# A change to a kernel

A Trainium2 kernel in raw Bass. Each change is traced through the code before it is run; then its result is given, and at the end why.

## The inputs

From the reference program:

~~~python
D_MODEL = 1024
BATCH = 1
SEQ = 512
DEPTH = 1
CHUNK = 64
HEAD_DIM = 64
N_HEADS_A = 8
N_HEADS_B = 8
WIDTH_A = N_HEADS_A * HEAD_DIM
WIDTH_B = N_HEADS_B * HEAD_DIM
Q_BLOCK = 128
LEFT_CHUNKS = 8
BAND_CHUNKS = LEFT_CHUNKS + 1
BAND = BAND_CHUNKS * CHUNK
REL_CLIP = 128
N_REL = 2 * REL_CLIP + 1
D_FF = 2816
EPS = 1e-6
N_MOD = 9
FORGET_BIAS_CENTER = 3.0
NEG_INF = -1e30
IN_SIZES = (WIDTH_A, WIDTH_A, WIDTH_A, N_HEADS_A, WIDTH_B, WIDTH_B, WIDTH_B, D_MODEL, D_MODEL)
IN_COLS = sum(IN_SIZES)
kernel_name = "hybrid_fox_chunkrel_macaron_block"
_drawn_inputs = setup_inputs
def setup_inputs(seed: int = 0) -> dict:
    key = jax.random.key(seed)
    ks = jax.random.split(key, 24)
    nrm = lambda k, shape, s: jax.random.normal(k, shape, jnp.float32) * s
    L, D = DEPTH, D_MODEL
    return {
        "x": nrm(ks[0], (BATCH, SEQ, D), 1.0),
        "c": nrm(ks[1], (BATCH, D), 1.0),
        "ada_w": nrm(ks[2], (L, D, N_MOD * D), 0.5 * D ** -0.5),
        "ada_b": nrm(ks[3], (L, N_MOD * D), 0.02),
        "norm_ffn1": 1.0 + nrm(ks[4], (L, D), 0.05),
        "ffn1_w_gate": nrm(ks[5], (L, D, D_FF), D ** -0.5),
        "ffn1_w_up": nrm(ks[6], (L, D, D_FF), D ** -0.5),
        "ffn1_w_down": nrm(ks[7], (L, D_FF, D), D_FF ** -0.5),
        "norm_mix": 1.0 + nrm(ks[8], (L, D), 0.05),
        "mix_w_in": nrm(ks[9], (L, D, IN_COLS), D ** -0.5),
        "forget_b": FORGET_BIAS_CENTER + nrm(ks[10], (L, N_HEADS_A), 0.1),
        "branch_gate_b": nrm(ks[11], (L, 2 * D), 0.02),
        "rel_bias": nrm(ks[12], (L, N_HEADS_B, N_REL), 0.5),
        "branch_w_a": nrm(ks[13], (L, WIDTH_A, D), WIDTH_A ** -0.5),
        "branch_w_b": nrm(ks[14], (L, WIDTH_B, D), WIDTH_B ** -0.5),
        "mix_w_out": nrm(ks[15], (L, D, D), D ** -0.5),
        "norm_ffn2": 1.0 + nrm(ks[16], (L, D), 0.05),
        "ffn2_w_gate": nrm(ks[17], (L, D, D_FF), D ** -0.5),
        "ffn2_w_up": nrm(ks[18], (L, D, D_FF), D ** -0.5),
        "ffn2_w_down": nrm(ks[19], (L, D_FF, D), D_FF ** -0.5),
        "final_norm": 1.0 + nrm(ks[20], (D,), 0.05),
    }
def setup_inputs(seed=0):
    import zlib
    import numpy as np
    out = dict(_drawn_inputs(seed))
    spreads = {}
    factors = {'ada_b': 4.029,
     'norm_ffn1': 7.643,
     'norm_mix': 8.0,
     'forget_b': 64.0,
     'branch_gate_b': 50.826,
     'rel_bias': 5.314,
     'norm_ffn2': 7.763}
    for name, (base, spread) in spreads.items():
        noise = np.random.default_rng([zlib.crc32(name.encode()), seed]).standard_normal(out[name].shape)
        drawn = base * np.exp(spread * noise) if base else spread * noise
        out[name] = __import__('jax').numpy.asarray(drawn.astype(out[name].dtype))
    for name, factor in factors.items():
        out[name] = (out[name] * factor).astype(out[name].dtype)
    return out
~~~

## The kernel

This version passes the check below. Parts that the changes do not touch are left out, as marked.

~~~python
from contextlib import ExitStack
import concourse.bass as bass
from concourse import mybir
ALU = mybir.AluOpType
ACT = mybir.ActivationFunctionType
F32 = mybir.dt.float32
F32R = mybir.dt.float32r
BF16 = mybir.dt.bfloat16
ds = bass.ds
P = 128
EPS = 1e-6
NEG_INF = -1e30
BIG = 3.0e38
def hybrid_block(nc, x, c, ada_w, ada_b, norm_ffn1, ffn1_w_gate, ffn1_w_up, ffn1_w_down,
                 norm_mix, mix_w_in, forget_b, branch_gate_b, rel_bias, branch_w_a, branch_w_b,
                 mix_w_out, norm_ffn2, ffn2_w_gate, ffn2_w_up, ffn2_w_down, final_norm, out):
    _, SEQ, D = x.shape
    DT = D // P
    TT = SEQ // P
    FF = ffn1_w_gate.shape[2]
    FT = FF // P
# ... lines 22 to 29 left out
    UT = 8
    FREE = 2
    START = 1
    Y_START = START + 2
    assert SEQ == 512 and DT == 8 and FT == 22 and WA == WB == 512 and REL_CLIP == 128
    PARTS = [(0, 8), (8, 8), (16, 6)]
    U_GU1 = 0
    U_DN1 = U_GU1 + 2 * FT
    U_FA = U_DN1 + 3 * DT
# ... lines 39 to 44 left out
    U_DN2 = U_GU2 + 2 * FT
    U_END = U_DN2 + 3 * DT
# ... lines 47 to 49 left out
    OFF_G = 3 * WA + HA + 3 * WB
    QKV_OFF = (OFF_A, OFF_B)
    ORDER = (1, 0)
# ... lines 53 to 59 left out
    C_NF = C_GB + 2 * DT
# ... lines 61 to 64 left out
    ADA0, ADA1, ADA2 = 4, FT // 2 - 1, DT // 2
# ... lines 66 to 69 left out
    N_FIRST = 4
    DUMMIES = 44
# ... lines 72 to 78 stand in the diff
        def sb(name, shape, dt=F32, stack=None):
            if stack is None:
                return ctx.enter_context(nc.sbuf_tensor(name, shape, dt, side="right", align_bytes=128 if shape[-1] >= P else 32))
            return stack.enter_context(nc.sbuf_tensor(name, shape, dt, align_bytes=128 if shape[-1] >= P else 32))
        def sem(name):
            return ctx.enter_context(nc.semaphore(name))
        xT = sb("xT", [P, DT, SEQ])
        hH = sb("hH", [P, DT, SEQ], F32R)
        hL = sb("hL", [P, DT, SEQ], F32R)
# ... lines 88 to 90 left out
        ident = sb("ident", [P, P])
        ones = sb("ones", [P, P])
# ... lines 93 to 95 left out
        prm = sb("prm", [P, P])
# ... lines 97 to 104 left out
        nrm = sb("nrm", [P, 5, TT])
        tmp = sb("tmp", [P, 2, SEQ])
        work = sb("work", [P, 2 * SEQ])
        ssqa = work[:, 0:SEQ]
# ... lines 109 to 123 left out
            actH = sb("actH", [P, FT, SEQ], F32R, stack=in_ffn)
# ... lines 125 to 158 left out
        modrow = tmp[0:1, 0, :]
        modrows = prm_in[0:ADA1 * AC // P, :]
# ... lines 161 to 167 stand in the diff
        B_DOWN = (6, 5)
        B_OUT = ((1, 2, 3), (5, 6, 5))
        B_V = 4
        B_IDLE = 3
        B_LAST = 3
# ... lines 173 to 179 stand in the diff
        rels_d = nc.dram_tensor("rels_d", [HB, 16, SEQ + 8], F32, kind="Internal").ap()
        relx_d = nc.dram_tensor("relx_d", [HB, SEQ + P], F32, kind="Internal").ap()
# ... lines 182 to 218 left out
        newton = sem("newton")
# ... lines 220 to 224 left out
        ssq_ps = sem("ssq_ps")
        silu_done = [[sem(f"silu{n}_{j}") for j in range(2)] for n in range(2)]
        prod_done = [[sem(f"prod{n}_{j}") for j in range(2)] for n in range(2)]
        actH_done = [sem(f"actH_done{n}") for n in range(2)]
        actL_done = [sem(f"actL_done{n}") for n in range(2)]
# ... lines 230 to 238 stand in the diff
        fa_act = sem("fa_act")
        negF_done = sem("negF_done")
# ... lines 241 to 273 left out
        xg_done = sem("xg_done")
        yt_done = [sem(f"yt_done{e}") for e in range(2)]
        y_ready = [sem(f"y_ready{e}") for e in range(2)]
        out_sent = sem("out_sent")
# ... lines 278 to 287 left out
        def pair_of(t, k):
            return t[:, k:k + 2, :].rearrange("p a b -> p (a b)")
        def regular(u):
# ... lines 291 to 300 stand in the diff
            s = (base + k) % 2
# ... lines 302 to 325 left out
        def sp_pairs(sp, br):
            offs = QKV_OFF[ORDER[br]]
            with sp.Fori(0, PAIRS // 2) as i:
                for pp in range(2):
                    for k in range(5):
                        if k < 3:
                            cols = ds(i * 2 * P + offs[k] + pp * P, P)
                        else:
                            cols = ds(i * 4 * P + OFF_G + ORDER[br] * D + (2 * pp + k - 3) * P, P)
# ... lines 335 to 340 left out
        def load_first_block(eng, b):
            for q in range(2):
                for m in range(2):
                    cols = slice(m * D + b * (AC // 2), m * D + (b + 1) * (AC // 2))
# ... lines 345 to 349 left out
        def _(sp):
# ... lines 351 to 358 left out
            def load_first_unit(u):
                r, _, _, landed_in = first_slot(u)
                sp.dma_start(r[:, :].rearrange("p (k n) -> p k n", k=UT),
                             tiles_of((ffn1_w_gate, ffn1_w_up)[u % 2], slice(u // 2 * P, (u // 2 + 1) * P))).then_inc(landed_in, 16)
# ... lines 363 to 369 left out
            for k in range(2):
                sp.wait_ge(lo_done, k + 1 + FREE)
                sp.dma_start(raw[k][:, :].rearrange("p (k n) -> p k n", k=UT),
                             tiles_of((ffn1_w_gate, ffn1_w_up)[k], slice(2 * P, 3 * P))).then_inc(raw_in[k], 16)
# ... lines 374 to 379 left out
            with sp.Fori(0, DT // 2) as i:
                for k in range(2):
                    sp_load(sp, U_OUT, 2, i, k, tiles_of(mix_w_out, ds(i * 2 * P + k * P, P)))
# ... lines 383 to 391 stand in the diff
            pool.wait_ge(consts_v, 3)
            nc.gpsimd.affine_select(out=ident[:, :], in_=ident[:, :], compare_op=ALU.not_equal, fill=1.0, base=0,
                                    pattern=[[-1, P]], channel_multiplier=1).then_inc(ident_made, 1)
            def first_rows(b):
                pool.wait_ge(adas_in[b][0], 32)
                nc.gpsimd.tensor_scalar(adasp[:, b, :], adas[:, b, 0, :], csilu[:, 0:1], None, ALU.mult).then_inc(adasp_step, 1)
                for k in range(1, ROWS_P):
                    scaled = sqx[:, 0:AC] if k % 2 else sqx[:, AC:]
                    pool.wait_ge(adasp_step, (b * ROWS_P + k) * 2 - 1 - b)
                    nc.gpsimd.tensor_scalar(scaled, adas[:, b, k, :], csilu[:, k:k + 1], None, ALU.mult).then_inc(adasp_step, 1)
# ... lines 402 to 426 left out
            def biases_a(i):
# ... lines 428 to 434 left out
                for t in T_ORDER:
                    own = biasA[:, :, T_OFF[t] + P * t:T_OFF[t] + P * (t + 1)]
                    nc.gpsimd.affine_select(out=own, in_=own, compare_op=ALU.is_ge, fill=NEG_INF, base=0,
# ... lines 438 to 444 stand in the diff
                    for b in range(ADA0):
# ... lines 446 to 459 left out
                if n == 2:
                    pool.wait_ge(unit_done, U_FA)
# ... lines 462 to 468 left out
                    pool.wait_ge(unit_done, U_FA + 3)
# ... lines 470 to 475 left out
        def _(act):
            def wait_apart(s, v):
                act.wait_ge(s, v)
            def prep(base, stride, i, k, n=UT):
                u = base + k
                if u >= U_END:
                    return
                s = u % 2
                act.wait_ge(raw_in[s], landed(base, stride, i, k))
                if u >= 2:
                    act.wait_ge(unit_done, u - 1 + i * stride)
                nc.scalar.activation(wH[s][:, :n * P], raw[s][:, :n * P], ACT.Copy).then_inc(hi_done, 1)
# ... lines 488 to 493 left out
            def prep_home(u, units):
                act.wait_ge(raw_in[u % 2], landed(u, 0, 0, 0))
                act.wait_ge(unit_done, units)
                nc.scalar.activation(home(u)[0], raw[u % 2][:, :], ACT.Copy).then_inc(hi_done, 1)
# ... lines 498 to 510 left out
            def half_square(m, d, e, nth):
                act.wait_ge(xh_done[m], nth)
                nc.scalar.activation(tmp[:, d % 2, HALF[e]], xT[:, d, HALF[e]], ACT.Square).then_inc(sqh_done[m], 1)
            def gate_up(n, u0, ada):
# ... lines 515 to 518 left out
                def hi(i, j):
                    wait_apart(prod_done[n][j], i + 1 + START)
                    nc.scalar.activation(actH[:, ds(i * 2 + j, 1), :], pr[:, j:j + 1, :], ACT.Copy).then_inc(actH_done[n], 1)
# ... lines 522 to 529 left out
                with act.Fori(1, FT // 2) as i:
                    for k in range(4):
                        if ada and k == 3:
                            act.wait_ge(ada_step, i * DT)
                            nc.scalar.activation(adacH[:, :], adac[:, :], ACT.Copy).then_inc(ada_hi, 1)
# ... lines 535 to 539 left out
            def squares(m, j, i):
                act.wait_ge(ssqa_done[m], i * 2 + j + START)
                wait_apart(x_done[m][j], i + 1 + START)
                nc.scalar.activation(tmp[:, j:j + 1, :], xT[:, ds(i * 2 + j, 1), :], ACT.Square).then_inc(sq_done[m], 1)
# ... lines 544 to 551 stand in the diff
                                t = ds(i * 2 + k // 3, 1)
                                nc.scalar.activation(xg[:, t, :], xT[:, t, :], ACT.Copy,
# ... lines 554 to 574 stand in the diff
                act.wait_ge(ada_step, DT * (ADA1 + ADA2))
                prep_home(U_FA + 2, 0)
                half_high(1, 0, range(2, 4))
                half_square(0, DT - 1, 1, 2)
                act.wait_ge(unit_done, U_FA)
                half_high(1, 0, range(4, 6))
                prep_home(U_FA + 3, U_FA)
                half_high(1, 0, range(6, DT))
                half_high(1, 1, range(DT))
            def to_ffn():
# ... lines 585 to 590 left out
                act.wait_ge(ssqa_done[1], 4 + START)
                half_square(1, 5, 0, 1)
                act.wait_ge(ssqa_done[1], 5 + START)
# ... lines 594 to 607 left out
            def forget_exp():
                act.wait_ge(fa_act, 1)
                nc.scalar.activation(fgate[:, 1, :], fgate[:, 0, :], ACT.Exp, scale=-1.0).then_inc(fa_act, 1)
            def forget_logs():
# ... lines 612 to 614 left out
                nc.scalar.activation(fgate[:, 4, :], fgate[:, 2, :], ACT.Exp, scale=-1.0).then_inc(fa_act, 1)
            def pairs(br):
                u0 = U_MIX[br]
                def body(i, first=False):
                    for pp in range(2):
# ... lines 620 to 622 left out
                        for k, dst, sc in ((0, qHH, SCALE), (1, kHL, 1.0)):
# ... lines 624 to 627 left out
                            for other in range(2 - k):
                                for h in range(2):
                                    nc.scalar.activation(dst[head_rows(h ^ other), h, :], bank[head_rows(h), k, :], ACT.Copy,
                                                         scale=sc).then_inc(qhi, 1)
# ... lines 632 to 687 left out
            def branch(br):
# ... lines 689 to 692 left out
                with act.Fori(0, DT // 4) as i:
                    for k in range(2):
                        prep(U_BR[br], 2, i, k + 2)
                        if br == 1:
                            for e in range(2):
                                t = ds(i * 4 + 2 * k + e, 1)
                                wait_apart(yadd_done, i * 4 + (2 * k + e + 1))
                                nc.scalar.activation(hH[:, t, :], ymix[:, t, :], ACT.Copy).then_inc(yhi, 1)
# ... lines 701 to 711 left out
            for d in range(DT):
                act.wait_ge(xt_psum, d + 1)
                nc.scalar.activation(xT[:, d, :], bank[:, XT_BANK[d % 4], :], ACT.Copy).then_inc(xt_done, 1)
            act.wait_ge(prm_T, 1)
            nc.scalar.activation(prm[:, :N_PRM], bank[:, 0, :N_PRM], ACT.Copy).then_inc(prm_done, 1)
            for u in range(2):
                first_prep(u, 0)
# ... lines 719 to 725 stand in the diff
            nc.scalar.activation(fgate[:, 3, :], bank[0:HA, B_FA, :], ACT.Relu, bias=nfb[:, :], scale=-1.0).then_inc(d_free[0], 1)
            pairs(0)
# ... lines 728 to 730 left out
            with act.Fori(0, DT // 2 - 2) as i:
                for k in range(2):
                    prep(U_OUT, 2, i, k + 2)
                    squares(1, k, i)
# ... lines 735 to 745 stand in the diff
            def wait_apart(s, v, at):
                dve.wait_ge(s, v)
                V.memset(at, 0.0)
            def prep(base, stride, i, k, n=UT):
                u = base + k
                if u >= U_END:
                    return
                s = u % 2
                dve.wait_ge(hi_done, u + 1 + i * stride)
                V.tensor_tensor(wL[s][:, :n * P], raw[s][:, :n * P], f32(wH[s][:, :n * P]), ALU.subtract).then_inc(lo_done, 1)
# ... lines 756 to 775 left out
            def mean_squares(q, ts):
                if q == 0:
                    dve.wait_ge(ssq_x, TT)
                    src = ssq0[:, ts]
                else:
                    dve.wait_ge(ssq_ps, q)
                    src = bank[:, B_SSQ, ts]
                V.tensor_scalar(nrm[:, 0, ts], src, 1.0 / D, EPS, ALU.mult, ALU.add).then_inc(ms_done, 1)
            def rstd(q, ts):
                dve.wait_ge(pow_done, q + 1)
                V.scalar_tensor_tensor(out=nrm[:, 2, ts], in0=nrm[:, 1, ts], scalar=-0.5, in1=nrm[:, 1, ts],
                                       op0=ALU.mult, op1=ALU.mult).then_inc(newton, 1)
                dve.wait_ge(newton, 3 * q + 1)
                V.tensor_tensor(nrm[:, 3, ts], nrm[:, 2, ts], nrm[:, 0, ts], ALU.mult).then_inc(newton, 1)
                dve.wait_ge(newton, 3 * q + 2)
                V.scalar_tensor_tensor(out=nrm[:, 4, ts], in0=nrm[:, 3, ts], scalar=1.5, in1=nrm[:, 1, ts],
                                       op0=ALU.add, op1=ALU.mult).then_inc(newton, 1)
                dve.wait_ge(newton, 3 * q + 3)
# ... lines 794 to 831 left out
            def half_residual(m, d, e, units, b):
                dve.wait_ge(half_done[m] if e == 0 else unit_done, units)
                V.scalar_tensor_tensor(out=xT[:, d, HALF[e]], in0=bank[:, b, HALF[e]], scalar=gres[:, m, d:d + 1],
                                       in1=xT[:, d, HALF[e]], op0=ALU.mult, op1=ALU.add).then_inc(xh_done[m], 1)
# ... lines 836 to 848 left out
            def prep_home(u, n=UT):
                dve.wait_ge(hi_done, u + 1)
                h, l = home(u)
                V.tensor_tensor(l[:, :n * P], raw[u % 2][:, :n * P], f32(h[:, :n * P]), ALU.subtract).then_inc(lo_done, 1)
# ... lines 853 to 895 left out
            def gate_up(n, u0, ada):
# ... lines 897 to 905 left out
                def body(i):
                    for k in range(4):
                        j = k // 2
                        if ada and k == 3:
                            dve.wait_ge(ada_hi, i)
                            V.tensor_tensor(adacL[:, :], adac[:, :], f32(adacH[:, :]), ALU.subtract).then_inc(ada_lo, 1)
                        if k % 2:
                            product(i, j)
                        prep(u0, 4, i, k + 2)
                        if k % 2:
                            lo(i, j)
                        if ada and k < 3:
                            ada_rows(-1, i, (range(4), range(4, 7), range(7, 8))[k], AC,
                                     adac[:, :].rearrange("p (a n) -> p a n", a=1))
                        if ada and k == 3:
                            ada_row(i)
# ... lines 922 to 933 left out
            def residual(m, j, i, b, u):
                dve.wait_ge(unit_done, u)
                V.scalar_tensor_tensor(out=xT[:, ds(i * 2 + j, 1), :], in0=bank[:, b:b + 1, :],
                                       scalar=gres[:, m, ds(i * 2 + j, 1)], in1=xT[:, ds(i * 2 + j, 1), :],
                                       op0=ALU.mult, op1=ALU.add).then_inc(x_done[m][j], 1)
            def add_squares(m, j, i):
                if isinstance(i, int) and 2 * i + j == DT - 1:
                    return
                dve.wait_ge(sq_done[m], i * 2 + j + 1)
                dve.wait_ge(ssqa_done[m], i * 2 + j + START)
                V.tensor_tensor(ssqa[:, :], ssqa[:, :], tmp[:, j, :], ALU.add).then_inc(ssqa_done[m], 1)
            def down(n, m, u0, ada):
                def columns():
                    c0, c1 = ADA0 * AC // P, (ADA0 + ADA1) * AC // P
                    dve.wait_ge(ada_sum, ADA1 + 1)
                    V.tensor_tensor(mod[:, c0:c1], bank[:, B_ADA, 0:c1 - c0], prm[:, C_AB + c0:C_AB + c1], ALU.add).then_inc(mod_done, 1)
                    dve.wait_ge(mod_done, ADA1 + 1 + START)
                    V.tensor_scalar(gres[:, 0, :], mod[:, M_G[0]:M_G[0] + DT], 0.5, None, ALU.mult).then_inc(cols_done, 1)
# ... lines 952 to 954 left out
                def body(i):
                    for k in range(6):
                        if ada and isinstance(i, int) and i == 0 and k == 2:
# ... lines 958 to 965 stand in the diff
                            ada_rows(ADA1, i, range(4 * (k // 2), 4 * (k // 2) + 4), AC2, adac2[:, ds(i, 1), :])
                if ada:
# ... lines 968 to 989 stand in the diff
                prep_home(U_FA + 1)
# ... lines 991 to 993 left out
                prep_home(U_FA + 2)
# ... lines 995 to 1054 left out
            def pairs(br):
                u0 = U_MIX[br]
                def body(i, first=False):
# ... lines 1058 to 1135 left out
            def branch(br):
                u0 = U_BR[br]
                with dve.Fori(0, DT // 4) as i:
                    for k in range(2):
                        dve.wait_ge(unit_done, i * 2 + u0 + k + 1)
                        for e in range(2):
                            t = ds(i * 4 + 2 * k + e, 1)
                            dve.wait_ge(gates_done, i * 4 + (DT * br + 2 * k + e + 1))
                            if br == 0:
                                V.tensor_tensor(ymix[:, t, :], bank[:, 2 + 2 * k + e:3 + 2 * k + e, :], gbuf[:, t, :],
                                                ALU.mult).then_inc(y_done, 1)
                            else:
                                V.tensor_tensor(gbuf[:, t, :], bank[:, 2 + 2 * k + e:3 + 2 * k + e, :], gbuf[:, t, :],
                                                ALU.mult).then_inc(y_done, 1)
# ... lines 1150 to 1155 left out
                        if br == 1:
                            for e in range(2):
                                t = ds(i * 4 + 2 * k + e, 1)
                                dve.wait_ge(yhi, i * 4 + (2 * k + e + 1))
                                V.tensor_tensor(hL[:, t, :], ymix[:, t, :], f32(hH[:, t, :]), ALU.subtract).then_inc(yH_ready, 1)
# ... lines 1161 to 1165 left out
            V.memset(ident[:, :], 0.0).then_inc(consts_v, 1)
            V.memset(ones[:, :], 1.0).then_inc(consts_v, 1)
            V.memset(mhalf[:, :], -0.5).then_inc(consts_v, 1)
            dve.wait_ge(consts_v, 2)
            V.tensor_copy(onesr[:, :], ones[:, 0:2]).then_inc(onesr_made, 1)
            dve.wait_ge(c_act, 1)
            mean_squares(0, slice(0, TT))
# ... lines 1173 to 1175 left out
            V.tensor_scalar(nfb[:, :], fb[:, :], -1.0, None, ALU.mult).then_inc(fa_sem, 1)
            gate_up(0, U_GU1, True)
# ... lines 1178 to 1184 stand in the diff
                            prm[:, C_AB + N_MOD * DT - N_LAST:C_AB + N_MOD * DT], ALU.add).then_inc(mod_done, 1)
            dve.wait_ge(mod_done, ADA1 + 2 + START)
            scale_columns(2, C_N2)
            V.tensor_scalar(gres[:, 2, :], mod[:, M_G[2]:M_G[2] + DT], 0.5, None, ALU.mult).then_inc(cols_done, 1)
            pairs(0)
            V.memset(ssqa[:, :], 0.0).then_inc(cols_done, 1)
# ... lines 1191 to 1193 left out
            def out_projection(i):
                for k in range(2):
                    residual(1, k, i, k, i * 2 + U_OUT + k + 1)
                    prep(U_OUT, 2, i, k + 2)
                    add_squares(1, k, i)
            with dve.Fori(0, DT // 2 - 2) as i:
                out_projection(i)
            to_ffn()
            gate_up(1, U_GU2, False)
# ... lines 1203 to 1214 stand in the diff
            def three(o, a, b, start, stop):
                T.matmul(o, a[0], b[0], start=start, stop=False)
                T.matmul(o, a[0], b[1], start=False, stop=False)
                return T.matmul(o, a[1], b[0], start=False, stop=stop)
# ... lines 1219 to 1232 left out
            def first_sums(b):
                for n in range(2 * AC // P):
# ... lines 1235 to 1238 left out
                    cols = slice(n % (AC // P) * P, (n % (AC // P) + 1) * P)
# ... lines 1240 to 1248 left out
            def first_units():
                def tiles(u, b):
                    _, wh, wl, _ = first_slot(u)
                    pe.wait_ge(lo_done, u + 1 + FREE)
                    for t in (2 * b, 2 * b + 1):
                        pe.wait_ge(hL_done, t + 1)
                        cols = slice(t * P, (t + 1) * P)
                        ins = three(bank[:, u, :], (wh[:, cols], wl[:, cols]), (hH[:, t, :], hL[:, t, :]), t == 0, t == DT - 1)
                    if b == DT // 2 - 1:
                        ins.then_inc(unit_done, 1)
                dummies(20)
                tiles(0, 0)
# ... lines 1261 to 1274 stand in the diff
                first_sums(3)
                tiles(2, 2)
                tiles(3, 2)
                for u in range(N_FIRST):
                    tiles(u, 3)
            def part(u, b, tiles, q, e):
                pe.wait_ge(lo_done, u + 1 + FREE)
                wh, wl = home(u)
                for t in tiles:
                    pe.wait_ge(hL_done, q * DT + t + 1)
                    cols = slice(t * P, (t + 1) * P)
                    ins = three(bank[:, b, HALF[e]], (wh[:, cols], wl[:, cols]), (hH[:, t, HALF[e]], hL[:, t, HALF[e]]),
# ... lines 1287 to 1294 stand in the diff
                    pe.wait_ge(ms_done, q)
# ... lines 1296 to 1302 stand in the diff
            def half_spread(q, e):
                pe.wait_ge(diag_done, q + 1)
                for t in range(e * TT // 2, (e + 1) * TT // 2):
                    ins = T.matmul(bank[:, B_BC[e], t * P:(t + 1) * P], ones[:, :], diag[:, t, :], start=True, stop=True)
                ins.then_inc(bc_done, 1)
            def ada_sums(i):
                pe.wait_ge(ada_lo, i)
                pe.wait_ge(mod_done, i - 1 + START)
                T.matmul(bank[0:1, B_ADA, :], onesr[:, 0:1], adacH[:, :], start=True, stop=False)
                T.matmul(bank[0:1, B_ADA, :], onesr[:, 0:1], adacL[:, :], start=False, stop=True).then_inc(ada_sum, 1)
            def last_sums(cols):
                pe.wait_ge(ada_step, DT * (ADA1 + ADA2))
                for n in cols:
# ... lines 1316 to 1329 stand in the diff
            def spread():
                pe.wait_ge(diag_done, 1)
                for t in range(TT):
                    ins = T.matmul(bank[:, B_BC[0], t * P:(t + 1) * P], ones[:, :], diag[:, t, :], start=True, stop=True)
                ins.then_inc(bc_done, 1)
            def gate_up(n, u0, ada):
                def body(i, k0):
                    for k in range(k0, 4):
                        pe.wait_ge((silu_done, prod_done)[k % 2][n][k // 2], i + START)
                        h_unit(i * 4 + u0 + k, (u0 + k) % 2, bank[:, k, :]).then_inc(unit_done, 1)
                    if ada:
                        ada_sums(i)
# ... lines 1342 to 1345 left out
            def down(n, m, u0, ada):
                def body(i):
                    for k in range(6):
                        k0, cnt = PARTS[k % 3]
                        j = k // 3
                        if k % 3 == 0:
                            pe.wait_ge(x_done[m][j], i + START)
                        pe.wait_ge(actL_done[n], k0 + cnt + START)
                        u = i * 6 + u0 + k
                        pe.wait_ge(lo_done, u + 1 + FREE)
                        for q in range(cnt):
                            f = k0 + q
                            ins = three(bank[:, 5 + j, :], tile((u0 + k) % 2, q), (actH[:, f, :], actL[:, f, :]),
                                        f == 0, f == FT - 1)
                        ins.then_inc(unit_done, 1)
                        if ada and isinstance(i, int) and k == 1:
                            pe.wait_ge(modrows_in, 16)
                            pe.wait_ge(mod_done, ADA1 + START)
                            rows = ADA1 * AC // P
# ... lines 1365 to 1375 stand in the diff
                    for n in range(cnt):
                        ins = three(bank[:, 5, :], tile((u6 + k) % 2, n), (actH[:, k0 + n, :], actL[:, k0 + n, :]),
                                    k0 + n == 0, k0 + n == FT - 1)
                    ins.then_inc(unit_done, 1)
                def some(k, tiles, e, start, stop):
                    wh, wl = home(u7 + k)
                    for n in tiles:
                        f = PARTS[k][0] + n
                        cols = slice(n * P, (n + 1) * P)
# ... lines 1385 to 1401 stand in the diff
                part(*f, (0, 1), 1, 0)
# ... lines 1403 to 1420 left out
                pe.wait_ge(lo_done, U_FA + 4 + FREE)
                wh, wl = home(U_FA + 3)
                for t in range(DT):
                    cols = slice(t * P, (t + 1) * P)
                    ins = three(bank[:, B_V, :], (wh[:, cols], wl[:, cols]), (hH[:, t, :], hL[:, t, :]), t == 0, t == DT - 1)
                ins.then_inc(unit_done, 1)
            def to_ffn():
                u4 = U_OUT + 4
                pe.wait_ge(x_done[1][0], 2 + START)
                h_unit(u4, u4 % 2, bank[:, 0, :]).then_inc(unit_done, 1)
                def some(n, tiles, e):
                    wh, wl = home(u4 + 1 + n)
                    for t in tiles:
                        cols = slice(t * P, (t + 1) * P)
# ... lines 1435 to 1437 left out
                pe.wait_ge(x_done[1][1], 2 + START)
                for n in range(3):
                    pe.wait_ge(lo_done, u4 + n + 2 + FREE)
                    some(n, range(DT), 0).then_inc(half_done[1], 1)
# ... lines 1442 to 1447 left out
                pe.wait_ge(xh_done[1], 4)
# ... lines 1449 to 1456 left out
                half_squares(1, 1, 4)
                units((0, 1, 2), (4, 5), 0)
                units((3,), range(0, 6), 0)
                half_spread(4, 1)
                units(range(N_FIRST), (6, 7), 0)
                for t in (0, 2):
# ... lines 1463 to 1468 stand in the diff
                    for pp in range(2):
                        g = i * 2 + (4 * br + pp)
# ... lines 1471 to 1475 left out
                        def scores():
                            for hh in range(2):
                                pe.wait_ge(o_ready[hh], g + START)
                            for t in T_ORDER:
                                w = P * (t + 1)
                                cols = slice(t * P, (t + 1) * P)
# ... lines 1482 to 1486 left out
                                for hh in range(2):
                                    o = flat(hh)[:, T_OFF[t]:T_OFF[t] + w]
                                    T.matmul(o, qL[:, hh, cols], kHL[:, hh, :w], start=False, stop=True).then_inc(s_done, 1)
# ... lines 1490 to 1537 left out
            def branch(br):
# ... lines 1539 to 1541 left out
                with pe.Fori(0, DT // 4) as i:
                    for k in range(2):
# ... lines 1544 to 1546 left out
                        for q, e in [(q, e) for q in range(PAIRS) for e in range(2)]:
                            if k == e == 0 and q == PAIRS - 1:
                                pe.wait_ge(o_ready[1], PAIRS * (br + 1) + START)
                            cols = slice((q * 2 + e) * P, (q * 2 + e + 1) * P)
# ... lines 1551 to 1568 left out
            T.transpose(bank[:, 0, :N_PRM], prm_in[:N_PRM, :], ident[:N_PRM, :N_PRM]).then_inc(prm_T, 1)
            pe.wait_ge(onesr_made, 1)
            pe.wait_ge(xt_done, DT)
            pe.wait_ge(c_act, 1)
            first_parts(0)
# ... lines 1574 to 1580 stand in the diff
            branch(0)
            pairs(1)
            branch(1)
            with pe.Fori(0, DT // 2 - 2) as i:
                for k in range(2):
                    pe.wait_ge(x_done[1][k], i + START)
                    if k == 0:
                        pe.wait_ge(lo_done, i * 2 + U_OUT + k + 1 + FREE)
                        for q in range(DT):
                            pe.wait_ge(yH_ready, q + 1)
                            ins = three(bank[:, k, :], tile((U_OUT + k) % 2, q), (hH[:, q, :], hL[:, q, :]),
                                        q == 0, q == DT - 1)
                    else:
                        ins = h_unit(i * 2 + U_OUT + k, (U_OUT + k) % 2, bank[:, k, :])
                    ins.then_inc(unit_done, 1)
# ... lines 1596 to 1614 stand in the diff
_OUTS = [((1, 512, 1024), 'float32')]
def kernel(**inputs):
# ... lines 1617 to 1632 left out
~~~

## The check

Each version is built for the chip and then run in the instruction-level simulator with its race detector on. The run must end, and the outputs must be finite and agree with the reference within bounds. A version can fail by a data race, a semaphore race, a deadlock, NaN or inf, wrong values, a read of memory that it has not written, or a refusal by the build. The simulator fills memory that was never written with NaN and refuses most reads of bytes that still belong to an earlier tile. The race detector takes semaphore waits and drains, with what follows from them, as order. Queue order serves between TensorE's matmuls and transposes, except in the row-tile case below; on another engine it does not order a compute instruction's write after an earlier compute instruction's read, whatever the distance. It also counts as data races, when nothing orders them, two engines on one PSUM bank and 32-partition quadrant, reads included; two matmuls from different row tiles of one tiling mode into one bank and quadrant; and two Pool instructions in which different Q7 cores both read or both write the same 16 partitions, the cores being counted from each operand's start partition. A wait on an engine's compute instruction covers its earlier compute instructions. Most reads of SBUF or PSUM bytes last written under another tensor's name are refused, padding included.

## Change 1, to the kernel above

~~~diff
--- before.py
+++ after.py
@@ -72,7 +72,7 @@
     N_LAST = ADA2 * AC2 // P
     HALF = (slice(0, SEQ // 2), slice(SEQ // 2, SEQ))
     HALF_T = (slice(0, TT // 2), slice(TT // 2, TT))
-    N_NORMS = 6
+    N_NORMS = 7
     assert (ADA0 + ADA1) * AC + ADA2 * AC2 == N_MOD * D
     ctx = ExitStack()
     with ctx:
@@ -161,7 +161,9 @@
         xg = adaw[:, :, :, :].rearrange("p a b n -> p (a b) n")
         at_end = ExitStack()
         with at_end:
-            y = sb("y", [P, TT, D], stack=at_end)
+            y_b = sb("y_b", [P, TT // 2, D], stack=at_end)
+            sb("up_to_gates", [P, 2 * FT * SEQ - TT // 2 * D], stack=at_end)
+            y_a = sb("y_a", [P, TT // 2, D], stack=at_end)
         bank = ctx.enter_context(nc.psum_tensor("bank", [P, 8, SEQ], F32))
         B_ADA, B_SSQ, B_FA = 4, 7, 2
         B_BC = (4, 6)
@@ -173,7 +175,7 @@
         B_ADA_START = (5, 6, 5, 6)
         B_ACC = 7
         XT_BANK = (1, 2, 5, 6)
-        Y_BANK = ((0, 1, 2, 3), (4, 5, 6, 0))
+        Y_BANK = ((0, 1, 2, 3), (4, 6, 0, 1))
         S_BANK = (2, 5)
         mod_d = nc.dram_tensor("mod_d", [1, ADA1 * AC], F32, kind="Internal").ap()
         negF_d = nc.dram_tensor("negF_d", [HA, SEQ], F32, kind="Internal").ap()
@@ -230,9 +232,9 @@
         x_done = [[sem(f"x_done{n}_{j}") for j in range(2)] for n in range(3)]
         sq_done = [sem(f"sq_done{n}") for n in range(3)]
         ssqa_done = [sem(f"ssqa_done{n}") for n in range(3)]
-        half_done = [sem(f"half_done{n}") for n in range(2)]
-        xh_done = [sem(f"xh_done{n}") for n in range(2)]
-        sqh_done = [sem(f"sqh_done{n}") for n in range(2)]
+        half_done = [sem(f"half_done{n}") for n in range(3)]
+        xh_done = [sem(f"xh_done{n}") for n in range(3)]
+        sqh_done = [sem(f"sqh_done{n}") for n in range(3)]
         ssqh_done = sem("ssqh_done")
         d_free = [sem(f"d_free{b}") for b in range(2)]
         fa_sem = sem("fa_sem")
@@ -291,10 +293,13 @@
             return wH[u % 2][:, :], wL[u % 2][:, :]
         HOME = {U_FA - 3: (pair_of(hH, 6), pair_of(hL, 6)), U_FA - 2: (pair_of(hH, 4), pair_of(hL, 4)),
                 U_FA + 2: (wH_y[1][:, :], wL_y[1][:, :]), U_FA + 3: (ptH[:, :UT * P], ptL[:, :UT * P]),
+                U_END - 3: (pair_of(hH, 6), pair_of(hL, 6)), U_END - 2: (pair_of(hH, 4), pair_of(hL, 4)),
                 U_OUT + 6: (wH_x[0][:, :], wL_x[0][:, :]), U_OUT + 7: (wH_x[1][:, :], wL_x[1][:, :]),
                 U_GU2 + 1: (wH_y[0][:, :], wL_y[0][:, :]), U_GU2 + 2: (wH_y[1][:, :], wL_y[1][:, :])}
         def home(u):
             return HOME[u] if u in HOME else regular(u)
+        def y_row(t):
+            return (y_a, y_b)[t // (TT // 2)][:, t % (TT // 2), :]
         def tiles_of(w, cols, n=UT, k0=0):
             return w.rearrange("a (k p) n -> p (a k) n", p=P)[:, k0:k0 + n, cols]
         def sp_load(sp, base, stride, i, k, src):
@@ -383,9 +388,11 @@
             sp_ffn(sp, ffn2_w_gate, ffn2_w_up, ffn2_w_down, U_GU2, U_DN2, False)
             for t in range(TT):
                 for e in range(2):
+                    if (t, e) == (TT - 1, 0):
+                        continue
                     sp.wait_ge(y_ready[e], t + 1)
                     cols = slice(e * SEQ, (e + 1) * SEQ)
-                    sp.dma_start(out[0, t * P:(t + 1) * P, cols], y[:, t, cols]).then_inc(out_sent, 16)
+                    sp.dma_start(out[0, t * P:(t + 1) * P, cols], y_row(t)[:, cols]).then_inc(out_sent, 16)
             sp.wait_ge(out_sent, 16 * 2 * TT)
         @block.gpsimd
         def _(pool):
@@ -438,7 +445,7 @@
                                             pattern=[[0, 2], [-1, P]], channel_multiplier=1).then_inc(biasA_masked, 1)
             pool.wait_ge(ssq_x, TT)
             for n in range(N_NORMS):
-                ts = slice(0, TT) if n in (0, N_NORMS - 1) else HALF_T[(n - 1) % 2]
+                ts = HALF_T[(n - 1) % 2] if n else slice(0, TT)
                 pool.wait_ge(ms_done, n + 1)
                 nc.gpsimd.tensor_tensor(nrm[:, 1, ts], nrm[:, 0, ts], mhalf[:, ts], ALU.pow).then_inc(pow_done, 1)
                 if n == 0:
@@ -544,8 +551,7 @@
             def down(n, m, u0):
                 def body(i):
                     for k in range(6):
-                        if not (isinstance(i, int) and n == 1 and k >= 4):
-                            prep(u0, 6, i, k + 2, PARTS[(k + 2) % 3][1])
+                        prep(u0, 6, i, k + 2, PARTS[(k + 2) % 3][1])
                         if k % 3 == 2:
                             squares(m, k // 3, i)
                             if n == 1:
@@ -554,21 +560,37 @@
                                                      scale=prm[:, ds(i * 2 + (C_NF + k // 3), 1)]).then_inc(xg_done, 1)
                 with act.Fori(0, DT // 2 - 1) as i:
                     body(i)
-                if n == 1:
-                    body(DT // 2 - 1)
-            def last_down():
-                i, u7 = DT // 2 - 1, U_FA - 3
-                prep(U_DN1, 6, i, 2, PARTS[2][1])
-                prep_home(u7, U_DN1)
-                prep_home(u7 + 1, U_DN1)
-                squares(0, 0, i)
+            def last_down(m, u0):
+                i, u7 = DT // 2 - 1, u0 + 3 * DT - 3
+                prep(u0, 6, i, 2, PARTS[2][1])
+                prep_home(u7, u0)
+                prep_home(u7 + 1, u0)
+                squares(m, 0, i)
+                if m == 2:
+                    last_scaled(DT - 2, slice(0, SEQ))
                 act.wait_ge(raw_in[(u7 + 2) % 2], landed(u7 + 2, 0, 0, 0))
                 act.wait_ge(unit_done, u7 - 1)
                 nc.scalar.activation(home(u7 + 2)[0][:, :PARTS[2][1] * P], raw[(u7 + 2) % 2][:, :PARTS[2][1] * P],
                                      ACT.Copy).then_inc(hi_done, 1)
-                prep_home(U_FA, u7)
-                act.wait_ge(ssqa_done[0], DT - 2 + START)
-                half_square(0, DT - 1, 0, 1)
+                if m == 0:
+                    prep_home(U_FA, u7)
+                act.wait_ge(ssqa_done[m], DT - 2 + START)
+                half_square(m, DT - 1, 0, 1)
+            def last_scaled(t, cols):
+                nc.scalar.activation(xg[:, t, cols], xT[:, t, cols], ACT.Copy,
+                                     scale=prm[:, C_NF + t:C_NF + t + 1]).then_inc(xg_done, 1)
+            def to_out():
+                for e in range(2):
+                    if e:
+                        half_square(2, DT - 1, e, e + 1)
+                    last_scaled(DT - 1, HALF[e])
+                    act.wait_ge(newton, 3 * (N_NORMS - 1 + e))
+                    for t in range(e * TT // 2, (e + 1) * TT // 2):
+                        act.wait_ge(yt_done[0], t + 1)
+                        nc.scalar.activation(y_row(t)[:, :SEQ], bank[:, Y_BANK[0][t], :], ACT.Copy,
+                                             scale=nrm[:, 4, t:t + 1]).then_inc(y_ready[0], 1)
+                act.wait_ge(y_ready[0], TT)
+                act.dma_start(out[0, (TT - 1) * P:, :SEQ], y_row(TT - 1)[:, :SEQ]).then_inc(out_sent, 16)
             def to_mix():
                 prep_home(U_FA + 1, U_FA - 2)
                 half_high(1, 0, range(0, 2))
@@ -719,7 +741,7 @@
             normed()
             gate_up(0, U_GU1, True)
             down(0, 0, U_DN1)
-            last_down()
+            last_down(0, U_DN1)
             to_mix()
             act.wait_ge(unit_done, U_FA + 1)
             nc.scalar.activation(fgate[:, 0, :], bank[0:HA, B_FA, :], ACT.Abs, bias=fb[:, :]).then_inc(fa_act, 1)
@@ -735,11 +757,8 @@
             to_ffn()
             gate_up(1, U_GU2, False)
             down(1, 2, U_DN2)
-            act.wait_ge(newton, 3 * N_NORMS)
-            for t in range(TT):
-                act.wait_ge(yt_done[0], t + 1)
-                nc.scalar.activation(y[:, t, :SEQ], bank[:, Y_BANK[0][t], :], ACT.Copy,
-                                     scale=nrm[:, 4, t:t + 1]).then_inc(y_ready[0], 1)
+            last_down(2, U_DN2)
+            to_out()
         @block.vector
         def _(dve):
             V = nc.vector
@@ -958,8 +977,7 @@
                             columns()
                         if k % 3 == 2:
                             residual(m, k // 3, i, 5 + k // 3, i * 6 + u0 + k + 1)
-                        if not (isinstance(i, int) and n == 1 and k >= 4):
-                            prep(u0, 6, i, k + 2, PARTS[(k + 2) % 3][1])
+                        prep(u0, 6, i, k + 2, PARTS[(k + 2) % 3][1])
                         if k % 3 == 2:
                             add_squares(m, k // 3, i)
                         if ada and k in (1, 3):
@@ -968,22 +986,32 @@
                     body(0)
                 with dve.Fori(int(ada), DT // 2 - 1) as i:
                     body(i)
-                if not ada:
-                    body(DT // 2 - 1)
-            def last_down():
-                i, u7 = DT // 2 - 1, U_FA - 3
+            def last_down(m, u0):
+                i, u7 = DT // 2 - 1, u0 + 3 * DT - 3
                 def ada_half(q):
                     ada_rows(ADA1, i, range(4 * q, 4 * q + 4), AC2, adac2[:, i:i + 1, :])
-                prep(U_DN1, 6, i, 2, PARTS[2][1])
+                prep(u0, 6, i, 2, PARTS[2][1])
                 prep_home(u7)
-                ada_half(0)
+                if m == 0:
+                    ada_half(0)
                 prep_home(u7 + 1)
-                residual(0, 0, i, 5, u7)
-                add_squares(0, 0, i)
+                residual(m, 0, i, 5, u7)
+                add_squares(m, 0, i)
                 prep_home(u7 + 2, PARTS[2][1])
-                prep_home(U_FA)
-                ada_half(1)
-                half_residual(0, DT - 1, 0, 1, B_DOWN[0])
+                if m == 0:
+                    prep_home(U_FA)
+                    ada_half(1)
+                half_residual(m, DT - 1, 0, 1, B_DOWN[0])
+            def to_out():
+                for e in range(2):
+                    if e:
+                        half_residual(2, DT - 1, e, U_END, B_DOWN[e])
+                    mean_squares(N_NORMS - 2 + e, HALF_T[e])
+                    rstd(N_NORMS - 2 + e, HALF_T[e])
+                    for t in range(e * TT // 2, (e + 1) * TT // 2):
+                        dve.wait_ge(yt_done[1], t + 1)
+                        V.tensor_scalar(y_row(t)[:, SEQ:], bank[:, Y_BANK[1][t], :], nrm[:, 4, t:t + 1], None,
+                                        ALU.mult).then_inc(y_ready[1], 1)
             def to_mix():
                 mean_squares(1, HALF_T[0])
                 diagonals(1, HALF_T[0])
@@ -1178,7 +1206,7 @@
             dve.wait_ge(relx_out, 16)
             V.memset(ssqa[:, :], 0.0).then_inc(cols_done, 1)
             down(0, 0, U_DN1, True)
-            last_down()
+            last_down(0, U_DN1)
             to_mix()
             dve.wait_ge(ada_sum, ADA1 + 2)
             V.tensor_tensor(mod[:, N_MOD * DT - N_LAST:], bank[:, B_LAST, 0:N_LAST],
@@ -1203,12 +1231,8 @@
             V.memset(ssqa[:, :], 0.0).then_inc(cols_done, 1)
             dve.wait_ge(cols_done, 6)
             down(1, 2, U_DN2, False)
-            mean_squares(N_NORMS - 1, slice(0, TT))
-            rstd(N_NORMS - 1, slice(0, TT))
-            for t in range(TT):
-                dve.wait_ge(yt_done[1], t + 1)
-                V.tensor_scalar(y[:, t, SEQ:], bank[:, Y_BANK[1][t], :], nrm[:, 4, t:t + 1], None,
-                                ALU.mult).then_inc(y_ready[1], 1)
+            last_down(2, U_DN2)
+            to_out()
         @block.tensor
         def _(pe):
             T = nc.tensor
@@ -1261,14 +1285,13 @@
                 tiles(1, 0)
                 first_parts(1)
                 first_sums(1)
-                dummies(20)
+                tiles(2, 0)
+                tiles(3, 0)
                 tiles(0, 1)
                 tiles(1, 1)
-                tiles(2, 0)
                 tiles(2, 1)
                 first_parts(2)
                 first_sums(2)
-                tiles(3, 0)
                 tiles(3, 1)
                 tiles(0, 2)
                 tiles(1, 2)
@@ -1287,8 +1310,8 @@
                                 t == 0, t == DT - 1)
                 return ins
             def half_squares(m, e, q):
-                if m == 0:
-                    pe.wait_ge(ssqa_done[0], DT - 1 + START)
+                if m != 1:
+                    pe.wait_ge(ssqa_done[m], DT - 1 + START)
                 else:
                     pe.wait_ge(ssqh_done, 2 * e + 2)
                 if e:
@@ -1296,7 +1319,7 @@
                 ts = range(e * TT // 2, (e + 1) * TT // 2)
                 for t in ts:
                     T.matmul(bank[:, B_SSQ, t:t + 1], ssqa[:, t * P:(t + 1) * P], ones[:, 0:1], start=t == ts[0], stop=False)
-                pe.wait_ge(sqh_done[m], (e + 1) * (1, 3)[m])
+                pe.wait_ge(sqh_done[m], (e + 1) * (1, 3, 1)[m])
                 for t in ts:
                     ins = T.matmul(bank[:, B_SSQ, t:t + 1], tmp[:, 1, t * P:(t + 1) * P], ones[:, 0:1], start=False, stop=t == ts[-1])
                 ins.then_inc(ssq_ps, 1)
@@ -1316,14 +1339,6 @@
                     b, e = n // (AC2 // P), n % (AC2 // P)
                     ins = T.matmul(bank[:, B_LAST, n:n + 1], adac2[:, b, e * P:(e + 1) * P], ones[:, 0:1], start=True, stop=True)
                 return ins
-            def token_squares(m):
-                pe.wait_ge(ssqa_done[m], DT - 1 + START)
-                for t in range(TT):
-                    T.matmul(bank[:, B_SSQ, t:t + 1], ssqa[:, t * P:(t + 1) * P], ones[:, 0:1], start=t == 0, stop=False)
-                pe.wait_ge(sq_done[m], DT)
-                for t in range(TT):
-                    ins = T.matmul(bank[:, B_SSQ, t:t + 1], tmp[:, 1, t * P:(t + 1) * P], ones[:, 0:1], start=False, stop=t == TT - 1)
-                ins.then_inc(ssq_ps, 1)
             def dummies(n):
                 for _ in range(n):
                     T.matmul(bank[:, B_IDLE, 0:2 * P], ident[:, :].bitcast(BF16)[:, 0:P], ident[:, :].bitcast(BF16), start=True, stop=True)
@@ -1365,11 +1380,12 @@
                             T.transpose(bank[:, B_ADA, :rows], modrows, ident[:rows, :rows]).then_inc(ada_sum, 1)
                 if ada:
                     body(0)
-                with pe.Fori(int(ada), DT // 2 - int(ada)) as i:
+                with pe.Fori(int(ada), DT // 2 - 1) as i:
                     body(i)
-            def last_down():
-                i, u6, u7 = DT // 2 - 1, U_FA - 6, U_FA - 3
-                pe.wait_ge(x_done[0][0], i + START)
+            def last_down(m, u0):
+                i, u6, u7 = DT // 2 - 1, u0 + 3 * DT - 6, u0 + 3 * DT - 3
+                q = (1, 3, N_NORMS - 2)[m]
+                pe.wait_ge(x_done[m][0], i + START)
                 for k in range(3):
                     k0, cnt = PARTS[k]
                     pe.wait_ge(lo_done, u6 + k + 1 + FREE)
@@ -1385,17 +1401,23 @@
                         ins = three(bank[:, B_DOWN[e], HALF[e]], (wh[:, cols], wl[:, cols]), (actH[:, f, HALF[e]], actL[:, f, HALF[e]]),
                                     start and n == tiles[0], stop and n == tiles[-1])
                     return ins
-                pe.wait_ge(x_done[0][1], i + START)
+                pe.wait_ge(x_done[m][1], i + START)
                 for k in range(3):
                     pe.wait_ge(lo_done, u7 + k + 1 + FREE)
                     ins = some(k, range(PARTS[k][1]), 0, k == 0, k == 2)
-                ins.then_inc(half_done[0], 1)
-                pe.wait_ge(x_done[0][0], i + 1 + START)
+                ins.then_inc(half_done[m], 1)
+                pe.wait_ge(x_done[m][0], i + 1 + START)
                 some(2, range(0, 3), 1, True, False)
-                half_squares(0, 0, 1)
+                half_squares(m, 0, q)
                 some(2, range(3, 6), 1, False, False).then_inc(unit_done, 1)
+                if m == 2:
+                    for t in range(TT // 2):
+                        turned_out(0, t, range(4))
+                    for t in range(TT // 2):
+                        turned_out(1, t, range(4))
                 some(1, range(UT), 1, False, False).then_inc(unit_done, 1)
-                half_spread(1, 0)
+                if m == 0:
+                    half_spread(1, 0)
                 some(0, range(UT), 1, False, True).then_inc(unit_done, 1)
             def to_mix():
                 f, q, k = (U_FA, B_FA), (U_FA + 1, 0), (U_FA + 2, 1)
@@ -1463,6 +1485,12 @@
                     units(range(N_FIRST), (t, t + 1), 1)
                 for u in range(N_FIRST):
                     units((u,), range(4, DT), 1)
+            def turned_out(e, t, qs):
+                for q in qs:
+                    pe.wait_ge(xg_done, 4 * e + q + 1 + (e == 1 and q == 3 and t >= TT // 2))
+                    ins = T.transpose(bank[:, Y_BANK[e][t], q * P:(q + 1) * P], xg[:, 4 * e + q, t * P:(t + 1) * P], ident[:, :])
+                if q == 3:
+                    ins.then_inc(yt_done[e], 1)
             def pairs(br):
                 u0 = U_MIX[br]
                 def body(i, first=False):
@@ -1574,7 +1602,7 @@
             first_sums(0)
             gate_up(0, U_GU1, True)
             down(0, 0, U_DN1, True)
-            last_down()
+            last_down(0, U_DN1)
             to_mix()
             pe.wait_ge(qL_zeroed, 1)
             pairs(0)
@@ -1596,19 +1624,15 @@
             to_ffn()
             gate_up(1, U_GU2, False)
             down(1, 2, U_DN2, False)
-            def turned_out(e, t):
-                for q in range(4):
-                    ins = T.transpose(bank[:, Y_BANK[e][t], q * P:(q + 1) * P], xg[:, 4 * e + q, t * P:(t + 1) * P], ident[:, :])
-                ins.then_inc(yt_done[e], 1)
-            pe.wait_ge(xg_done, 4)
-            for t in range(TT):
-                turned_out(0, t)
-            token_squares(2)
-            pe.wait_ge(xg_done, DT)
-            for t in range(TT):
-                if t == TT - 1:
-                    pe.wait_ge(y_ready[0], 1)
-                turned_out(1, t)
+            last_down(2, U_DN2)
+            for t in range(TT // 2, TT):
+                turned_out(0, t, range(4))
+            half_squares(2, 1, N_NORMS - 1)
+            pe.wait_ge(y_ready[0], TT // 2)
+            for t in range(TT // 2, TT):
+                turned_out(1, t, range(3))
+            for t in range(TT // 2, TT):
+                turned_out(1, t, (3,))
 _INS = ['x', 'c', 'ada_w', 'ada_b', 'norm_ffn1', 'ffn1_w_gate', 'ffn1_w_up', 'ffn1_w_down', 'norm_mix', 'mix_w_in',
         'forget_b', 'branch_gate_b', 'rel_bias', 'branch_w_a', 'branch_w_b', 'mix_w_out', 'norm_ffn2', 'ffn2_w_gate',
         'ffn2_w_up', 'ffn2_w_down', 'final_norm']
~~~

### Trace

1. Hunks in order.
- `N_NORMS` 6→7.
- `y` becomes `y_b` [P,2,1024], filler `up_to_gates`, `y_a` [P,2,1024].
- `Y_BANK[1]` becomes (4,6,0,1).
- `half_done`, `xh_done`, `sqh_done` grow to three.
- `HOME` gains U_END-3 and U_END-2, in hH/hL tiles 6-7 and 4-5. `y_row` is new.
- SP skips out piece (3,0), and ACT sends it.
- Pool halves every norm after n=0.
- ACT, DVE and PE: `last_down(m, u0)` also serves m=2, and `down` runs three trips; on ACT and DVE `to_out` replaces the tail.
- PE: 20 dummies go, and `tiles(2,0)`, `tiles(3,0)` move up. `half_squares` takes m=2, `token_squares` goes, and `turned_out` gains per-q waits.

2. Space and aliasing. `y_b` is 8192 B and the filler is (22528-2048)*4 = 81920 B, so `y_a` starts at 90112 B. `actH` is 22*512*4 = 45056 B, and twice that is 90112. Hence `y_a` lies past an actH/actL pair, and `y_b` covers actH tiles 0-3. The declarations after `actH` are left out; the name and the arithmetic agree with gate buffers there. Does a write of `y_b` beat PE's reads of actH? Rows t=2,3 need `yt_done[0]` ≥ 3, whose transposes follow `some(0, range(UT), 1, ...)` on PE. A wait on that instruction covers the earlier matmuls. The `y_a` rows are written while PE still reads actH/actL, but in different bytes. The filler is never read.

3. Unit numbering. U_END = U_DN2+24. `down` trips i=0..2 prepare up to U_DN2+7+12 = U_DN2+19. `last_down` prepares +20 (6 tiles), +21 and +22 in homes, and +23 in its regular slot. Counts of `hi_done`/`lo_done` stay one per unit. PE's `unit_done`: 18 from the trips, 3 for u6, then after `some(2, range(3,6))`, `some(1)` and `some(0)`, so the total reaches U_END. `half_residual(..., U_END, ...)` can be met.

4. Are the homes free? `prep_home(u7, u0)` waits `unit_done` ≥ U_DN2, which is every gate/up unit that read hH/hL. PARTS[0] and PARTS[1] have 8 tiles, so the full raw copy is right. Unit +23 waits `unit_done` ≥ u7-1, which covers unit u7-2, the last regular user of its parity slot. DVE follows through `hi_done`.

5. PSUM in the m=2 `last_down`. Tile 6 accumulates in bank 5 after `x_done[2][0]` = 3+1. Tile 7's first half enters bank 6 after `x_done[2][1]` ≥ 4, when tile 5 has been read. Its second half enters bank 5 after `x_done[2][0]` ≥ 5, when tile 6 has been read. Banks 0, 1, 4, 6 and 7 receive other writes meanwhile, never bank 5, so no start flag clears that group's bits.

6. Bank 6 again: `turned_out(1, 1, ...)` writes it, and DVE reads it in `half_residual(2, 7, 0, 1, 6)`. Is that ordered? The preceding `turned_out(1, 0)` at q=3 waits `xg_done` ≥ 4+3+1 = 8. Scalings: six in the trips, tile 6 makes 7, and tile 7's first half makes 8. That last one follows `half_square`'s wait on `xh_done[2]` ≥ 1, incremented by the very read in question.

7. Squares. `ssqa_done[2]` starts from START; seven additions give 8, and `half_squares` waits DT-1+START = 8. Tile 7's square goes to tmp[1], whose tile-5 content was added by value 7, the value ACT waits for. `sqh_done[2]` is awaited at 1 and 2, and two are sent. On bank 7, the second half waits `ms_done` ≥ 6, which `mean_squares(5)` produces after its read.

8. Norm numbers. Norms 1..6 alternate `HALF_T[(n-1)%2]`: 5→first, 6→second, matching DVE. `ssq_ps` reaches 5 and then 6. ACT's `newton` waits are 3*6 = 18 and 3*7 = 21, as `rstd(5)` and `rstd(6)` end. Pool needs seven `ms_done`, and seven are given.

9. Could the tail deadlock? PE at `xg_done` ≥ 8 needs ACT's `half_square`, which needs DVE's first half residual, which needs `half_done[2]`, already sent. DVE then takes the norm and `yt_done[1]` = 1,2, both sent before `some(1)`. PE reaches U_END, then transposes into banks 2,3. It waits in `half_squares(2,1,6)` for `sqh_done[2]` = 2. ACT gets there after `newton` 18 and `yt_done[0]` 2, plus `xh_done[2]` 2 from DVE. None of these needs a later PE step.

10. Reuse of banks 0 and 1. PE waits `y_ready[0]` ≥ 2, so ACT has read rows 0 and 1. The q=0..2 transposes need `xg_done` ≤ 7. q=3 for t=2,3 needs 9, given by tile 7's second half on ACT before its `newton` 21 wait. `yt_done[1]` reaches 4. Banks 2 and 3 are ACT's while DVE takes 0 and 1, with no shared bank. Bank 4 was last used before gate/up, and those readers precede `hL_done`.

11. Output. SP sends 7 pieces and ACT one after `y_ready[0]` ≥ 4; `out_sent` totals 128 = 16*2*TT. Only the full total is awaited, so the two queues sharing the semaphore cannot let it pass early. An ACT-issued DMA is legal HWDGE, as the Trainium skill's "DMA: Bandwidth & Descriptors" states.

12. The start. `dummies` write bank 3 (B_IDLE), and `tiles(3,0)` accumulates there. The only printed calls inside `first_units` now come before it, so nothing overwrites the partial. Banks 2 and 3 do not meet the first sums' banks 5,6 or B_ACC 7. The moved units now wait `lo_done` ≥ 6 and 7 before `first_sums(2)`. Would DVE split unit 3 only after work that needs `first_sums(2)`? That order stands in left-out lines, so it stays open. Units 0-3 have their own `first_slot` buffers and loads, and no printed line ties unit 3's split to block 2.

13. Weighing. Every printed count closes. The riskiest new access is the transpose into bank 6 beside DVE's read of tile 7's half, closed by `xg_done` ≥ 8 behind `xh_done[2]` ≥ 1. The residual risks are the unseen split order at the start (a deadlock if unfavourable) and the unseen layout behind `actH`. The forecast is that the version passes.

Verdict before the run: it passes the check (chance of passing: 77 in 100).

### Result

The version passed the check.

## Why change 1 passed

A near version failed with a data race:

~~~text
RaceCondition: Single-core race (core 0)
READ(actH) without proper synchronization with prior op WRITE(y) which is Activation instruction #631, but this READ is only synchronized with Activation instructions through #630.
Prior Instruction I-2157 : ACT Activation wait:S[yt_done0]>=1 out=[dt.float32@y_set:[[4096, 128], [1, 512]]] in=[dt.float32@bank_set:[[4096, 128], [1, 512]], 0, dt.float32@nrm_set+16:[[20, 128], [1, 1]], 0] func=ActivationFunctionType.Copy  update:S[y_ready0]++1
[cut]
~~~

From that version to this one (the hunks that bear on the fault; one other is left out):

~~~diff
--- before.py
+++ after.py
@@ -162,5 +162,7 @@
         at_end = ExitStack()
         with at_end:
-            y = sb("y", [P, TT, D], stack=at_end)
+            y_b = sb("y_b", [P, TT // 2, D], stack=at_end)
+            sb("up_to_gates", [P, 2 * FT * SEQ - TT // 2 * D], stack=at_end)
+            y_a = sb("y_a", [P, TT // 2, D], stack=at_end)
         bank = ctx.enter_context(nc.psum_tensor("bank", [P, 8, SEQ], F32))
         B_ADA, B_SSQ, B_FA = 4, 7, 2
@@ -297,4 +299,6 @@
         def home(u):
             return HOME[u] if u in HOME else regular(u)
+        def y_row(t):
+            return (y_a, y_b)[t // (TT // 2)][:, t % (TT // 2), :]
         def tiles_of(w, cols, n=UT, k0=0):
             return w.rearrange("a (k p) n -> p (a k) n", p=P)[:, k0:k0 + n, cols]
@@ -584,8 +588,8 @@
                     for t in range(e * TT // 2, (e + 1) * TT // 2):
                         act.wait_ge(yt_done[0], t + 1)
-                        nc.scalar.activation(y[:, t, :SEQ], bank[:, Y_BANK[0][t], :], ACT.Copy,
+                        nc.scalar.activation(y_row(t)[:, :SEQ], bank[:, Y_BANK[0][t], :], ACT.Copy,
                                              scale=nrm[:, 4, t:t + 1]).then_inc(y_ready[0], 1)
                 act.wait_ge(y_ready[0], TT)
-                act.dma_start(out[0, (TT - 1) * P:, :SEQ], y[:, TT - 1, :SEQ]).then_inc(out_sent, 16)
+                act.dma_start(out[0, (TT - 1) * P:, :SEQ], y_row(TT - 1)[:, :SEQ]).then_inc(out_sent, 16)
             def to_mix():
                 prep_home(U_FA + 1, U_FA - 2)
@@ -1007,5 +1011,5 @@
                     for t in range(e * TT // 2, (e + 1) * TT // 2):
                         dve.wait_ge(yt_done[1], t + 1)
-                        V.tensor_scalar(y[:, t, SEQ:], bank[:, Y_BANK[1][t], :], nrm[:, 4, t:t + 1], None,
+                        V.tensor_scalar(y_row(t)[:, SEQ:], bank[:, Y_BANK[1][t], :], nrm[:, 4, t:t + 1], None,
                                         ALU.mult).then_inc(y_ready[1], 1)
             def to_mix():
~~~

The easiest place to break was the early write of output rows 0 and 1. `last_down` on PE issues `turned_out(0, t, range(4))` for t = 0, 1 before `some(1, range(UT), 1, False, False)` and `some(0, range(UT), 1, False, True)`, which still read actH and actL. ACT may write row 0 at `yt_done[0]` ≥ 1.

In the near version `y` overlapped actH, as its message shows. That it began at actH's base is inferred, since the message prints no address. From that base, row 0 (1024 fp32) lay on actH tiles 0 and 1, which `some(0, ...)` reads. The message gives exactly that pair of tensors: READ(actH) against ACT #631, the WRITE(y) behind `S[yt_done0]>=1`. The late `some(0, ...)` is the likely reader.

`y_row` now sends rows 0 and 1 to `y_a`. It stands behind `y_b` (8192 B) and `up_to_gates` (81920 B), so it starts 90112 B on, the size of two 45056 B buffers. Rows 2 and 3 go to `y_b`, over tiles 0 to 3. They wait for `yt_done` ≥ 3, whose transposes PE issues after `some(0, ...)`.

The deciding rule comes from the check's text: queue order serves between TensorE's matmuls and transposes, except in the row-tile case, and a wait on one covers the earlier ones. The placement of actL and the gate buffers is left out.

On a chip. No chip run of this version is shown, and a pass in the simulator leaves that open.

The trace in hindsight. The forecast was right, and step 2 decided it: it names the overlap of `y_b` with actH tiles 0-3, the address 90112 and the wait that orders rows 2 and 3.

Step 12 is false in "The moved units now wait `lo_done` ≥ 6 and 7 before `first_sums(2)`". `u + 1 + FREE` with FREE = 2 gives 5 and 6. `tiles(2, 0)` also stood before `first_sums(2)` already, so only `tiles(3, 0)` newly precedes it.

The pass settles the open doubt there, since no deadlock arose in the simulator. It also shows, for the simulator, that the layout behind `actH`, which step 2 inferred from the name and the arithmetic, causes no fault; it does not print that layout. Step 12 rested on left-out lines for the split order.

To carry over. When a tail is overlapped with the last matmuls and its output buffer reuses their operands' space, compare each output row's bytes with the operand tiles still to be read after the semaphore that releases that row.
